# A change to a kernel

A Trainium2 kernel in Tile for eight cores. Each change is traced through the code before it is run; then its result is given, and at the end why.

## The inputs

From the reference program:

~~~python
D_MODEL = 1024
BATCH = 1
SEQ = 2048
DEPTH = 1
CHUNK = 64
D_MIX = D_MODEL
HEAD_DIM = 64
N_HEADS_A = 8
N_HEADS_B = 8
D_A = N_HEADS_A * HEAD_DIM
D_B = N_HEADS_B * HEAD_DIM
SG_BLOCK = 128
Q_BLOCK = 128
D_FF = 2816
CONV_W = 3
EPS = 1e-6
D_IN = 2 * D_A + 3 * D_B + N_HEADS_B
kernel_name = "hymba_gmlp_fox_convffn"
_drawn_inputs = setup_float32
def setup_float32(seed: int = 0) -> dict:
    key = jax.random.key(0)
    ks = jax.random.split(key, 14)
    L = DEPTH
    nrm = jax.random.normal
    return {
        "x": nrm(ks[0], (BATCH, SEQ, D_MODEL), jnp.float32),
        "norm_mix_g": 1.0 + 0.02 * nrm(ks[1], (L, D_MODEL), jnp.float32),
        "w_in": nrm(ks[2], (L, D_MODEL, D_IN), jnp.float32) * D_MODEL ** -0.5,
        "f_bias": 3.0 + 0.5 * nrm(ks[3], (L, N_HEADS_B), jnp.float32),
        "sg_ln_g": 1.0 + 0.02 * nrm(ks[4], (L, N_HEADS_A, HEAD_DIM), jnp.float32),
        "sg_w": nrm(ks[5], (L, N_HEADS_A, SG_BLOCK, SG_BLOCK), jnp.float32) * SG_BLOCK ** -0.5,
        "sg_b": 1.0 + 0.1 * nrm(ks[6], (L, N_HEADS_A, SG_BLOCK), jnp.float32),
        "w_out": nrm(ks[7], (L, D_MIX, D_MODEL), jnp.float32) * D_MIX ** -0.5,
        "norm_ffn_g": 1.0 + 0.02 * nrm(ks[8], (L, D_MODEL), jnp.float32),
        "w_up": nrm(ks[9], (L, D_MODEL, 2 * D_FF), jnp.float32) * D_MODEL ** -0.5,
        "w_conv": nrm(ks[10], (L, CONV_W, 2 * D_FF), jnp.float32) * CONV_W ** -0.5,
        "b_conv": 0.02 * nrm(ks[11], (L, 2 * D_FF), jnp.float32),
        "w_down": nrm(ks[12], (L, D_FF, D_MODEL), jnp.float32) * D_FF ** -0.5,
        "norm_final_g": 1.0 + 0.02 * nrm(ks[13], (D_MODEL,), jnp.float32),
    }
def setup_float32(seed=0):
    import zlib
    import numpy as np
    out = dict(_drawn_inputs(seed))
    spreads = {}
    factors = {'norm_mix_g': 3.347,
     'sg_ln_g': 7.966,
     'norm_ffn_g': 12.255,
     'b_conv': 24.799,
     'norm_final_g': 20.645,
     'sg_b': 2.865}
    for name, (base, spread) in spreads.items():
        noise = np.random.default_rng([zlib.crc32(name.encode()), seed]).standard_normal(out[name].shape)
        drawn = base * np.exp(spread * noise) if base else spread * noise
        out[name] = __import__('jax').numpy.asarray(drawn.astype(out[name].dtype))
    for name, factor in factors.items():
        out[name] = (out[name] * factor).astype(out[name].dtype)
    return out
def setup_inputs():
    return {k: jnp.asarray(v).astype(jnp.bfloat16) for k, v in setup_float32(0).items()}
~~~

## The kernel

This version passes the check below.

~~~python
import numpy as np
import concourse.bass as bass
from concourse import mybir
from concourse.kernels.custom_comms.operand import get_peer_info
from concourse.libnrt import PhysicalAddress, logical_to_physical_core_id
BF = mybir.dt.bfloat16
F32 = mybir.dt.float32
AF = mybir.ActivationFunctionType
ALU = mybir.AluOpType
AX = mybir.AxisListType
NEG = -1.0e30
EPS = 1e-6
GROUPS = [list(range(8))]
NJ = 22
HC = 24
def input_shard_spec():
    return {"x": (None, ("core_a", "core_b", "hbm"), None)}
def kernel(tc, ins, outs):
    ET = mybir.EngineType
    with tc.manual_schedule(engines={ET.PE, ET.Activation, ET.DVE, ET.SP}):
        _kernel(tc, ins, outs)
def _kernel(tc, ins, outs):
    nc = tc.nc
    out = outs[0]
    V, S, P, T = nc.vector, nc.scalar, nc.gpsimd, nc.tensor
    SYNC = mybir.DependencyInfo(mybir.DependencyClass.Sync, mybir.DependencyReason.DATA)
    def gate(dma, on):
        tc.add_manual_dep(dma.ins, on.ins.name, SYNC, reason="pace the weight loads")
    cpool_cm = tc.sbuf_pool(name="const", bufs=1)
    cpool = cpool_cm.__enter__()
    big_cm = tc.sbuf_pool(name="big", bufs=1)
    big = big_cm.__enter__()
    WO, LATE, X2 = 45056, 45056 + 16384, 45056 + 16384 + 24576
    xs = cpool.tile([128, 2, 1024], BF, name="xs")
    ident = cpool.tile([128, 128], BF, name="ident")
    mask_ts = cpool.tile([128, 128], BF, name="mask_ts")
    mask_st = cpool.tile([128, 128], BF, name="mask_st")
    w_out = big.tile([128, 8, 1024], BF, name="w_out", offset=WO)
    o_last = big.tile([128, 4, 7, 256], BF, name="o_last", offset=WO)
    w_up = [cpool.tile([128, 8, 2, 256], BF, name=f"w_up{c}") for c in range(8)]
    w_up += [big.tile([128, 8, 2, 256], BF, name=f"w_up{c}", offset=LATE + 8192 * (c - 8)) for c in range(8, 11)]
    x2 = big.tile([128, 2, 1024], F32, name="x2", offset=X2)
    prm_a = cpool.tile([128, 24], F32, name="prm_a")
    prm_b = cpool.tile([128, 88], F32, name="prm_b")
    prm_c = cpool.tile([128, 88], F32, name="prm_c")
    gfin = cpool.tile([128, 1024], BF, name="gfin")
    eps = cpool.tile([128, 1], F32, name="eps")
    mhalf = cpool.tile([128, 1], F32, name="mhalf")
    hm = [[cpool.tile([128, 4, 130], BF, name=f"hm{m}{h}") for h in range(2)] for m in range(2)]
    halo_s = cpool.tile([128, 16], BF, name="halo_s")
    halo_r = cpool.tile([128, 9, 16], BF, name="halo_r")
    w_vf = big.tile([128, 8, 520], BF, name="w_vf", offset=0)
    w_qk = [big.tile([128, 8, 512], BF, name=f"w_qk{w}", offset=8320 + 8192 * w) for w in range(2)]
    w_ua = [big.tile([128, 8, 512], BF, name=f"w_ua{w}", offset=8320 + 16384 + 8192 * w) for w in range(2)]
    PT = [big.tile([128, n * 512], BF, name=f"PT{n}", offset=o)
          for n, o in ((1, 31744), (2, 29696), (3, 26624), (4, 35840), (5, 21504), (6, 15360), (7, 8192), (8, 0))]
    w_dn = [big.tile([128, 2, 1024], BF, name=f"w_dn{c}", offset=4096 * c) for c in range(11)]
    r8 = lambda ap: ap.rearrange("(k p) -> k p", p=128)
    prm_in_a = cpool.tile([24, 128], BF, name="prm_in_a")
    fb = cpool.tile([128, 8], BF, name="fb")
    nc.scalar.dma_start(out=prm_in_a[0:8, :], in_=r8(ins["norm_mix_g"][0]))
    nc.scalar.dma_start(out=fb[:], in_=ins["f_bias"][0].partition_broadcast(128))
    for m in range(2):
        nc.sync.dma_start(out=xs[:, m, :], in_=ins["x"][0, m * 128:(m + 1) * 128, :])
    w_in = ins["w_in"][0].rearrange("(k p) c -> p k c", p=128)
    for h in range(2):
        nc.sync.dma_start(out=w_vf[:, 4 * h:4 * h + 4, :], in_=w_in[:, 4 * h:4 * h + 4, 2048:2568])
    for w in range(2):
        nc.sync.dma_start(out=w_qk[w][:], in_=w_in[:, :, 1024 + 512 * w:1536 + 512 * w])
    for w in (1, 0):
        nc.sync.dma_start(out=w_ua[w][:], in_=w_in[:, :, 512 * w:512 * w + 512])
    pp_cm = tc.psum_pool(name="ps", bufs=1)
    pp = pp_cm.__enter__()
    turn = {"n": 0, "A": 0, "B": 0, "mod": 3}
    def bank(b, name, dt=F32, n=1):
        turn["n"] += 1
        return pp.tile([128, (512 if dt == F32 else 1024) * n], dt, name=f"{name}_{turn['n']}", offset=2048 * b)
    with tc.sbuf_pool(name="st1", bufs=1) as sp:
        def ps_1(name, dt=F32):
            turn["A"] += 1
            return bank((turn["A"] - 1) % turn["mod"], name, dt)
        def ps_2(name, dt=F32):
            turn["B"] += 1
            return bank(3 + 2 * ((turn["B"] - 1) % 2), name, dt, 2)
        def ps_t(name, dt=F32):
            return bank(7, name, dt)
        prm_in_b = sp.tile([88, 128], BF, name="prm_in_b")
        prm_in_c = sp.tile([88, 128], BF, name="prm_in_c")
        sel = sp.tile([128, 2], F32, name="sel")
        ones = sp.tile([128, 128], F32, name="ones")
        negtri = sp.tile([128, 128], F32, name="negtri")
        negone = sp.tile([128, 128], F32, name="negone")
        lng = big.tile([128, 512], BF, name="lng", offset=LATE + 20544)
        sgw = big.tile([128, 8, 128], BF, name="sgw", offset=LATE + 21568)
        S.preload_act_table_set("natural_log_exp_and_others")
        warm = sp.tile([128, 512], BF, name="warm")
        V.memset(ones[:], 1.0)
        V.memset(warm[:], 0.0)
        V.memset(negone[:], -1.0)
        V.memset(eps[:], EPS)
        sel_np = np.zeros((128, 2), np.float32)
        for r0, nr in ((0, 24), (64, 3)):
            sel_np[r0:r0 + nr, 0] = -1.0 * (np.arange(nr) % 3 >= 1)
            sel_np[r0:r0 + nr, 1] = -1.0 * (np.arange(nr) % 3 == 2)
        P.dma_start(out=sel[:], in_=nc.inline_tensor(sel_np, name="sel_tab")[:, :])
        P.affine_select(out=ident[:], in_=ones[:], pattern=[[-1, 128]], compare_op=ALU.is_equal, fill=0.0, base=0,
                        channel_multiplier=1)
        P.affine_select(out=negtri[:], in_=negone[:], pattern=[[1, 128]], compare_op=ALU.is_ge, fill=0.0, base=0,
                        channel_multiplier=-1)
        wps0 = ps_t("warm_ps")
        def warm_up(n):
            for _ in range(n):
                T.matmul(wps0[:, 0:512], lhsT=warm[:, 0:128], rhs=warm[:], start=True, stop=True)
        warm_up(8)
        nc.sync.dma_start(out=lng[:], in_=ins["sg_ln_g"][0].rearrange("h d -> (h d)").partition_broadcast(128))
        nc.sync.dma_start(out=prm_in_b[0:44, :], in_=r8(ins["w_conv"][0, 0]))
        nc.sync.dma_start(out=prm_in_b[44:88, :], in_=r8(ins["w_conv"][0, 1]))
        nc.sync.dma_start(out=prm_in_c[0:44, :], in_=r8(ins["w_conv"][0, 2]))
        nc.sync.dma_start(out=prm_in_c[44:88, :], in_=r8(ins["b_conv"][0]))
        qT = big.tile([128, 2048], BF, name="qT", offset=LATE)
        kT = big.tile([128, 2048], BF, name="kT", offset=LATE + 4096)
        vr = big.tile([128, 16, 65], BF, name="vr", offset=LATE + 8192)
        q_snd = big.tile([64, 8, 256], BF, name="q_snd", offset=LATE + 10272)
        k_snd = big.tile([64, 8, 256], BF, name="k_snd", offset=LATE + 14368)
        c_snd = sp.tile([24, 256], BF, name="c_snd")
        v_snd = big.tile([128, 8, 2, 65], BF, name="v_snd", offset=LATE + 18464)
        pair = lambda x: float(np.array([x * 0x10001], np.uint32).view(np.float32)[0])
        one2, mone2 = pair(0x3F80), pair(0xBF80)
        P.memset(kT[64:128, :].bitcast(F32), 0.0)
        P.memset(qT[64:128, :].bitcast(F32), 0.0)
        P.memset(qT[64:70, :].bitcast(F32), one2)
        P.memset(kT[96:97, :].bitcast(F32), mone2)
        P.memset(v_snd[:, :, :, 64:65], 1.0)
        zeros = sp.tile([128, 128], BF, name="zeros")
        V.memset(zeros[:], 0.0)
        V.memset(mhalf[:], -0.5)
        V.memset(halo_r[:, 0, :], 0.0)
        P.affine_select(out=mask_ts[:], in_=zeros[:], pattern=[[-1, 128]], compare_op=ALU.is_ge, fill=NEG, base=0,
                        channel_multiplier=1)
        P.affine_select(out=mask_st[:], in_=zeros[:], pattern=[[1, 128]], compare_op=ALU.is_ge, fill=NEG, base=0,
                        channel_multiplier=-1)
        P.dma_start(out=sgw[:], in_=ins["sg_w"][0].rearrange("h t s -> t h s"))
        P.dma_start(out=prm_in_a[8:16, :], in_=r8(ins["norm_ffn_g"][0]))
        P.dma_start(out=prm_in_a[16:24, :], in_=ins["sg_b"][0])
        junk = sp.tile([128, 1024], BF, name="junk")
        ss = sp.tile([128, 2], F32, name="ss")
        rs = sp.tile([128, 2], F32, name="rs")
        xn = sp.tile([128, 2, 1024], BF, name="xn")
        hT = sp.tile([128, 8, 256], BF, name="hT")
        tpa = ps_1("tpa", BF)
        T.transpose(tpa[:, 0:8], prm_in_a[0:8, :], ident[0:8, 0:8])
        ssb = sp.tile([128, 2], F32, name="ssb")
        def squares(m, c):
            S.activation(out=junk[:, 0:c], in_=xs[:, m, 0:c], func=AF.Square, accum_out=ss[:, m:m + 1])
            V.tensor_tensor_reduce(out=xn[:, m, c:1024], in0=xs[:, m, c:1024], in1=xs[:, m, c:1024], scale=1.0 / 1024,
                                   scalar=EPS, op0=ALU.mult, op1=ALU.add, accum_out=ssb[:, m:m + 1])
        def rstd(m):
            S.activation(out=rs[:, m:m + 1], in_=ss[:, m:m + 1], func=AF.Ln, bias=ssb[:, m:m + 1], scale=1.0 / 1024)
            S.activation(out=rs[:, m:m + 1], in_=rs[:, m:m + 1], func=AF.Exp, scale=-0.5)
        tps = []
        def turned(m):
            tps.append(ps_2("tpx", BF))
            for k in range(8):
                T.transpose(tps[m][:, k * 128:(k + 1) * 128], xn[:, m, k * 128:(k + 1) * 128], ident[:])
        def to_hT(m, k0, k1):
            V.tensor_tensor(
                out=hT[:, k0:k1, m * 128:m * 128 + 128],
                in0=tps[m][:, 128 * k0:128 * k1].rearrange("p (k t) -> p k t", k=k1 - k0),
                in1=prm_a[:, k0:k1].unsqueeze(2).to_broadcast([128, k1 - k0, 128]),
                op=ALU.mult,
            )
        squares(0, 512)
        rstd(0)
        squares(1, 768)
        for h in range(2):
            V.tensor_scalar(out=xn[:, 0, 512 * h:512 * h + 512], in0=xs[:, 0, 512 * h:512 * h + 512], scalar1=rs[:, 0:1],
                            scalar2=None, op0=ALU.mult)
        V.tensor_copy(out=prm_a[:, 0:8], in_=tpa[:, 0:8])
        turned(0)
        rstd(1)
        S.activation(out=xn[:, 1, :], in_=xs[:, 1, :], func=AF.Copy, scale=rs[:, 1:2])
        warm_up(2)
        for k in range(0, 8, 2):
            to_hT(0, k, k + 2)
        ls = sp.tile([128, 2, 8], F32, name="ls")
        fa = sp.tile([128, 2, 8], F32, name="fa")
        fe = sp.tile([128, 2, 8], F32, name="fe")
        fps = ps_1("fps")
        vps = ps_2("vps")
        for m in range(2):
            for k in range(8):
                T.matmul(vps[:, m * 512:(m + 1) * 512], lhsT=hT[:, k, m * 128:(m + 1) * 128], rhs=w_vf[:, k, 0:512],
                         start=(k == 0), stop=(k == 7))
                if m == 0 and k == 3:
                    turned(1)
                    to_hT(1, 0, 4)
                    for x in range(4, 8):
                        S.activation(out=hT[:, x, 128:256], in_=tps[1][:, x * 128:(x + 1) * 128], func=AF.Copy,
                                     scale=prm_a[:, x:x + 1])
            for k in range(8):
                T.matmul(fps[:, m * 8:m * 8 + 8], lhsT=hT[:, k, m * 128:(m + 1) * 128], rhs=w_vf[:, k, 512:520],
                         start=(k == 0), stop=(k == 7))
        V.tensor_tensor(out=fa[:], in0=fps[:, 0:16].rearrange("p (m h) -> p m h", m=2),
                        in1=fb[:].unsqueeze(1).to_broadcast([128, 2, 8]), op=ALU.add)
        S.activation(out=fe[:], in_=fa[:], func=AF.Abs)
        S.activation(out=fe[:], in_=fe[:], func=AF.Exp, scale=-1.0)
        S.activation(out=fe[:], in_=fe[:], func=AF.Ln, bias=1.0)
        V.scalar_tensor_tensor(out=ls[:], in0=fa[:], scalar=0.0, in1=fe[:], op0=ALU.min, op1=ALU.subtract)
        ls3 = sp.tile([128, 2, 8, 3], F32, name="ls3")
        for m in range(2):
            for e in range(2):
                V.tensor_copy(out=ls3[:, m, 4 * e:4 * e + 4, :],
                              in_=ls[:, m, :].rearrange("p (c e) -> p c e", e=2)[:, :, e].unsqueeze(2).to_broadcast([128, 4, 3]))
        for m in range(2):
            for e in range(2):
                S.copy(out=v_snd[:, 4 * e:4 * e + 4, m, 0:64],
                       in_=vps[:, m * 512:(m + 1) * 512].rearrange("p (c e d) -> p e c d", e=2, d=64)[:, e])
        ch = sp.tile([24, 256], BF, name="ch")
        cm = sp.tile([24, 256], BF, name="cm")
        r1 = sp.tile([24, 256], F32, name="r1")
        def decay():
            cps = ps_1("cps")
            l0 = ls3[:, 0].rearrange("p h a -> p (h a)")
            l1 = ls3[:, 1].rearrange("p h a -> p (h a)")
            T.matmul(cps[0:24, 0:128], lhsT=l0, rhs=negtri[:], start=True, stop=True)
            T.matmul(cps[0:24, 128:256], lhsT=l0, rhs=negone[:], start=True, stop=False)
            T.matmul(cps[0:24, 128:256], lhsT=l1, rhs=negtri[:], start=False, stop=True)
            V.tensor_copy(out=ch[:], in_=cps[0:24, 0:256])
            V.scalar_tensor_tensor(out=r1[:], in0=ch[:], scalar=sel[0:24, 0:1], in1=cps[0:24, 0:256], op0=ALU.mult, op1=ALU.add)
            V.tensor_copy(out=cm[:], in_=r1[:])
            V.scalar_tensor_tensor(out=c_snd[:], in0=cm[:], scalar=sel[0:24, 1:2], in1=r1[:], op0=ALU.mult, op1=ALU.add)
        for w, snd in ((0, q_snd), (1, k_snd)):
            scl = 0.125 if w == 0 else 1.0
            for cp in range(2):
                ps = ps_1("qkps")
                for c in range(2):
                    for k in range(8):
                        T.matmul(ps[:, c * 256:(c + 1) * 256],
                                 lhsT=w_qk[w][:, k, (2 * cp + c) * 128:(2 * cp + c + 1) * 128],
                                 rhs=hT[:, k, :], start=(k == 0), stop=(k == 7))
                for e in range(2):
                    src = ps[64 * e:64 * e + 64, :].rearrange("p (c t) -> p c t", c=2)
                    dst = snd[:, 4 * e + 2 * cp:4 * e + 2 * cp + 2, :]
                    if cp == 0:
                        S.activation(out=dst, in_=src, func=AF.Copy, scale=scl)
                    else:
                        V.tensor_scalar(out=dst, in0=src, scalar1=scl, scalar2=None, op0=ALU.mult)
                if w == 0 and cp == 0:
                    decay()
        with tc.collective(replica_groups=GROUPS, shared_outs=[qT[0:64, :], kT[0:64, :], kT[67:70, :], vr[:]], sems=3) as cc:
            s_c, s_qk, s_v = cc.sems
            n_c = cc.remote_dma_broadcast_einops(
                kT[67:70, :].rearrange("p (r t) -> p r t", r=8), c_snd[:], remote_sem=s_c, rearrange="R (S a) t -> S a R t")
            nv = cc.remote_dma_broadcast_einops(
                vr[:].rearrange("p (r m) d -> p r (m d)", r=8), v_snd[:].rearrange("p s m d -> p s (m d)"),
                remote_sem=s_v, rearrange="R p S f -> S p R f")
            n = cc.remote_dma_broadcast_einops(
                qT[0:64, :].rearrange("p (r t) -> p r t", r=8), q_snd[:], remote_sem=s_qk, rearrange="R p S f -> S p R f")
            n += cc.remote_dma_broadcast_einops(
                kT[0:64, :].rearrange("p (r t) -> p r t", r=8), k_snd[:], remote_sem=s_qk, rearrange="R p S f -> S p R f")
            cc.wait_inc(s_c, n_c, acquire=[kT[67:70, :]])
            cc.wait_inc(s_qk, n, acquire=[qT[0:64, :], kT[0:64, :]])
            cc.wait_inc(s_v, nv, acquire=[vr[:]])
        nmz = sp.tile([128, 16, 98], BF, name="nmz")
        P.memset(nmz[:].rearrange("p i c -> p (i c)").bitcast(F32), 0.0)
        u = sp.tile([128, 2, 512], BF, name="u")
        va = big.tile([128, 2, 512], F32, name="va", offset=X2)
        cen = big.tile([128, 2, 512], F32, name="cen", offset=X2 + 4096)
        vn = sp.tile([128, 2, 512], BF, name="vn")
        ua_ps = {}
        def ua(half, dst, m, k0=0, k1=8):
            if k0 == 0:
                ua_ps[half, m] = ps_2("uaps")
            ps = ua_ps[half, m]
            for k in range(k0, k1):
                T.matmul(ps[:, 0:512], lhsT=hT[:, k, m * 128:(m + 1) * 128], rhs=w_ua[half][:, k, :],
                         start=(k == 0), stop=(k == 7))
            if k1 == 8:
                S.activation(out=dst[:, m, :], in_=ps[:, 0:512], func=AF.Gelu)
        hv = lambda t: t[:].rearrange("p m (h d) -> p (m h) d", d=64)
        mu = sp.tile([128, 16], F32, name="mu")
        var = sp.tile([128, 16], F32, name="var")
        wT = sp.tile([128, 8, 128], BF, name="wT")
        pre = sp.tile([128, 8], F32, name="pre")
        tot = sp.tile([128, 8], F32, name="tot")
        selr = sp.tile([128, 128], F32, name="selr")
        oh = sp.tile([128, 8], BF, name="oh")
        om = sp.tile([128, 8], BF, name="om")
        o1 = sp.tile([128, 8], F32, name="o1")
        ol2 = sp.tile([128, 8, 2], BF, name="ol2")
        P.memset(pre[:], 0.0)
        P.memset(selr[64:70, :], 1.0)
        P.memset(selr[64:67, :], 0.0)
        def offsets():
            V.tensor_copy(out=tot[64:70, :], in_=kT[64:70, :].rearrange("p (r t) -> p r t", r=8)[:, :, 255])
            V.tensor_tensor_scan(out=pre[64:70, 1:8], data0=ones[64:70, 0:7], data1=tot[64:70, 0:7], initial=0.0,
                                 op0=ALU.mult, op1=ALU.add)
            ops = ps_1("ops")
            T.matmul(ops[:, 0:8], lhsT=selr[64:70, :], rhs=pre[64:70, :], start=True, stop=True)
            r3 = slice(64, 67)
            V.tensor_copy(out=oh[r3, :], in_=ops[r3, 0:8])
            V.scalar_tensor_tensor(out=o1[r3, :], in0=oh[r3, :], scalar=sel[r3, 0:1], in1=ops[r3, 0:8], op0=ALU.mult, op1=ALU.add)
            V.tensor_copy(out=om[r3, :], in_=o1[r3, :])
            for e in range(2):
                V.scalar_tensor_tensor(out=ol2[r3, :, e], in0=om[r3, :], scalar=sel[r3, 1:2], in1=o1[r3, :],
                                       op0=ALU.mult, op1=ALU.add)
            V.tensor_copy(out=kT[r3, :].bitcast(F32).rearrange("p (r t) -> p r t", r=8),
                          in_=ol2[r3].rearrange("p r e -> p (r e)").bitcast(F32).unsqueeze(2).to_broadcast([3, 8, 128]))
        part = big.tile([128, 16, 32], F32, name="part", offset=33792)
        def head_sums(dst):
            src, w = hv(va), 32
            while w > 1:
                P.tensor_tensor(out=part[:, :, 0:w], in0=src[:, :, 0:w], in1=src[:, :, w:2 * w], op=ALU.add)
                src, w = part, w // 2
            P.tensor_tensor(out=dst[:], in0=part[:, :, 0], in1=part[:, :, 1], op=ALU.add)
        ua(1, va, 0)
        offsets()
        ua(1, va, 1)
        def conv_prm():
            tpb = ps_1("tpb", BF)
            T.transpose(tpb[:, 0:88], prm_in_b[:], ident[0:88, 0:88])
            T.transpose(tpb[:, 128:216], prm_in_c[:], ident[0:88, 0:88])
            T.transpose(tpb[:, 256:280], prm_in_a[:], ident[0:24, 0:24])
            V.tensor_copy(out=prm_a[:, 8:24], in_=tpb[:, 264:280])
            V.tensor_copy(out=prm_b[:], in_=tpb[:, 0:88])
            V.tensor_copy(out=prm_c[:], in_=tpb[:, 128:216])
        conv_prm()
        def sg_cen():
            head_sums(mu)
            P.tensor_scalar(out=mu[:], in0=mu[:], scalar1=1.0 / 64, scalar2=None, op0=ALU.mult)
            P.tensor_tensor(out=hv(cen), in0=hv(va), in1=mu[:].unsqueeze(2).to_broadcast([128, 16, 64]), op=ALU.subtract)
        def sg_sq():
            P.tensor_tensor(out=va[:], in0=cen[:], in1=cen[:], op=ALU.mult)
        def sg_gain(x):
            m, c = x // 2, slice(256 * (x % 2), 256 * (x % 2) + 256)
            P.tensor_tensor(out=cen[:, m, c], in0=cen[:, m, c], in1=lng[:, c], op=ALU.mult)
        def sg_var():
            head_sums(var)
        def sg_vn():
            S.activation(out=var[:], in_=var[:], func=AF.Ln, bias=eps[:], scale=1.0 / 64)
            S.activation(out=var[:], in_=var[:], func=AF.Exp, scale=-0.5)
            P.tensor_tensor(out=hv(vn), in0=hv(cen), in1=var[:].unsqueeze(2).to_broadcast([128, 16, 64]), op=ALU.mult)
        def sg_wT():
            tpw = ps_t("tpw", BF)
            for h in range(8):
                T.transpose(tpw[:, h * 128:(h + 1) * 128], sgw[:, h, :], ident[:])
            S.copy(out=wT[:].rearrange("p h t -> p (h t)"), in_=tpw[:])
            P.memset(wT[64:128, :, 0:64], 0.0)
        o_snd = sp.tile([128, 16, 64], BF, name="o_snd")
        reduces = []
        pm_of, ov_of, rec_of, p2_of = {}, {}, {}, {}
        def p1_chunk(g, i, b0, b1):
            if g not in pm_of:
                pm_of[g] = sp.tile([128, 2, 4], F32, name="pm", tag="pm", bufs=3)
            ps = ps_1("p1")
            n = (b1 - b0) * 128
            diag = b1 == i + 1
            T.matmul(ps[:, 0:n], lhsT=qT[:, i * 128:(i + 1) * 128], rhs=kT[:, b0 * 128:b1 * 128], start=True, stop=not diag)
            if diag:
                T.matmul(ps[:, n - 128:n], lhsT=ident[:], rhs=mask_ts[:], start=False, stop=True)
            r = V.tensor_reduce(out=pm_of[g][:, i % 2, b0 // 4:b0 // 4 + 1], in_=ps[:, 0:n], axis=AX.X, op=ALU.max)
            reduces.append((n, r))
        def p1_max(g):
            V.tensor_reduce(out=nmz[:, 2 * g:2 * g + 2, 96], in_=pm_of[g][:, :, 0:g // 2 + 1], axis=AX.X, op=ALU.max)
        def rowmax(g):
            tr = ps_1("tr")
            for il in range(2):
                T.matmul(tr[0:97, il * 128:il * 128 + 128], lhsT=nmz[:, 2 * g + il, 0:97], rhs=ident[:], start=True, stop=True)
            V.tensor_copy(out=qT[96:97, g * 256:(g + 1) * 256], in_=tr[96:97, 0:256])
        def p2_half(g, c, h, x):
            if h == 0:
                p2_of[g, c] = bank(3 + 2 * x, "p2", n=2)
            ps = p2_of[g, c]
            pt = PT[g]
            q0 = g * 256
            n = 512 * h
            for b in range(4 * c + 2 * h, 4 * c + 2 * h + 2):
                diag = b >= 2 * g
                w = 128 if b == 2 * g + 1 else 256
                T.matmul(ps[:, n:n + w], lhsT=kT[:, b * 128:(b + 1) * 128], rhs=qT[:, q0 + 256 - w:q0 + 256],
                         start=True, stop=not diag)
                if diag:
                    T.matmul(ps[:, n:n + 128], lhsT=ident[:], rhs=mask_st[:], start=False, stop=True)
                n += w
            if h == 1 or 4 * c + 2 == 2 * g + 2:
                S.activation(out=pt[:, c * 1024:c * 1024 + n], in_=ps[:, 0:n], func=AF.Exp)
                return n
            return 0
        in_t = lambda g: g > 3 or g in (0, 2)
        def pv_part(g, il, b0, b1):
            pt = PT[g]
            if g not in ov_of:
                ov_of[g] = bank(7 if in_t(g) else 2, "ov")
            ov = ov_of[g]
            i = 2 * g + il
            for b in range(b0, b1):
                o0 = b * 256 + (il * 128 if b < 2 * g + 1 else 0)
                T.matmul(ov[:, il * 65:il * 65 + 65], lhsT=pt[:, o0:o0 + 128], rhs=vr[:, b, :], start=(b == 0), stop=(b == i))
        def pv_rec(g):
            rec_of[g] = sp.tile([128, 2], F32, name="rec", tag="rec", bufs=2)
            V.reciprocal(out=rec_of[g][:], in_=ov_of[g][:, 0:130].rearrange("p (i d) -> p i d", i=2)[:, :, 64])
        def pv_norm(g):
            V.tensor_tensor(out=o_snd[:, 2 * g:2 * g + 2, :],
                            in0=ov_of[g][:, 0:130].rearrange("p (i d) -> p i d", i=2)[:, :, 0:64],
                            in1=rec_of[g][:].unsqueeze(2).to_broadcast([128, 2, 64]), op=ALU.mult)
        def attention(extra):
            p1 = [(g, i, b0, min(b0 + 4, i + 1)) for g in range(7, -1, -1) for i in (2 * g, 2 * g + 1) for b0 in range(0, i + 1, 4)]
            p2 = [(g, c, h) for g in range(7, -1, -1) for c in range((2 * g + 5) // 4) for h in range(2) if 4 * c + 2 * h < 2 * g + 2]
            pv = [(g, il, b0, min(b0 + 4, 2 * g + il + 1)) for g in range(7, -1, -1) for il in range(2)
                  for b0 in range(0, 2 * g + il + 1, 4)]
            pe = dve = act = pool = 0.0
            a_free, b_free = [0.0, 0.0, 0.0], [0.0, 0.0]
            ready_q, ready_p, normed, ov_at, later = {}, {}, {8: 0.0}, {}, []
            left = lambda lst, g: sum(1 for x in lst if x[0] == g)
            hop = 110
            INF = 1e12
            mixed = []
            fill = extra["fill"]
            trq = []
            while p1 or p2 or pv:
                cand = []
                if p1:
                    cand.append((min(a_free) + hop, 1))
                if trq:
                    cand.append((max(trq[0][1], min(a_free) + hop), 0))
                if p2:
                    g, c, h = p2[0]
                    if h:
                        t = 0.0
                    elif g in ready_q:
                        t = max(ready_q[g], min(b_free) + hop)
                    else:
                        t = INF
                    cand.append((t, 3))
                if pv:
                    g = pv[0][0]
                    if g not in ready_p or (g <= 3 and p1):
                        t = INF
                    elif g > 3:
                        t = max(ready_p[g], normed[g + 1]) if g + 1 in normed else INF
                    else:
                        t = max([ready_p[g]] + [normed[x] for x in (g + 2,) if x in normed and x < 8]) if g == 3 or g + 2 in normed else INF
                    cand.append((t, 2))
                now = [k for t, k in cand if t <= pe]
                if now:
                    k = min(now, key=lambda k: {0: 0, 1: 1, 2: 3, 3: 2 if act < pe + 250 else 4}[k])
                else:
                    t, k = min(cand + [(x[0], 9) for x in later])
                    assert t < INF
                    pe0, pe = pe, max(pe, t)
                for it in sorted([x for x in later if x[0] <= pe], key=lambda x: x[0]):
                    later.remove(it)
                    it[1](it[0])
                if not now and len(mixed) == 3 and fill and turn["mod"] == 2:
                    while fill and pe0 + 263 <= t + 100:
                        fill.pop(0)()
                        pe0 += 263
                    pe = max(pe, pe0)
                if k == 9:
                    continue
                if k == 0:
                    g, _ = trq.pop(0)
                    rowmax(g)
                    pe += 132
                    dve = max(dve, pe + hop) + 335
                    a_free[a_free.index(min(a_free))] = dve
                    ready_q[g] = dve + hop
                elif k == 1:
                    g, i, b0, b1 = p1.pop(0)
                    n = (b1 - b0) * 128
                    pe += n * 0.52 + (66 if b1 == i + 1 else 0)
                    x = a_free.index(min(a_free))
                    dve = max(dve, pe + hop) + 67 + 1.042 * n
                    a_free[x] = dve
                    p1_chunk(g, i, b0, b1)
                    lf = left(p1, g)
                    if not lf:
                        p1_max(g)
                        dve += 80
                        def mix(t, x):
                            nonlocal pe, dve
                            turn["mod"] = 2
                            extra["mix", x]()
                            mixed.append(x)
                            pe = max(pe, t) + (270 if x < 2 else 540)
                            dve = max(dve, pe + hop) + (1100 if x < 2 else 700)
                            if x < 2:
                                later.append((dve + (hop if x else -500), lambda t: mix(t, x + 1)))
                        trq.append((g, dve + hop))
                        if g == 0:
                            later.append((dve + hop, lambda t: mix(t, 0)))
                    if (g, lf) in extra:
                        tp, ta, td = extra[g, lf]()
                        pe += tp
                        if td:
                            dve = max(dve, pe + hop) + td
                        if ta:
                            act = max(act, pe + hop) + ta
                elif k == 3:
                    g, c, h = p2.pop(0)
                    if h == 0:
                        bx = b_free.index(min(b_free))
                        b_free[bx] = INF
                    n = p2_half(g, c, h, bx)
                    pe += (2 * 133) if 4 * c + 2 * h < 2 * g else 4 * 66 + 66
                    if n:
                        act = max(act, pe + hop) + 52 + n / 1.2
                        b_free[bx] = act
                    if not left(p2, g):
                        ready_p[g] = act + hop
                else:
                    g, il, b0, b1 = pv.pop(0)
                    if g == 3:
                        ov_at[g] = 2
                        a_free[2] = INF
                    pv_part(g, il, b0, b1)
                    pe += (b1 - b0) * 34
                    if not left(pv, g):
                        def rec(t, g=g):
                            nonlocal dve
                            pv_rec(g)
                            dve = max(dve, t) + 77
                            later.append((dve + hop, lambda t, g=g: norm(t, g)))
                        def norm(t, g):
                            nonlocal dve
                            pv_norm(g)
                            dve = max(dve, t) + 205
                            normed[g] = dve + hop
                        later.append((pe + hop, rec))
            while later:
                it = min(later, key=lambda x: x[0])
                later.remove(it)
                it[1](it[0])
            for f in fill:
                f()
        outa = sp.tile([128, 2, 512], BF, name="outa")
        mix_s = sp.tile([128, 2, 4, 128], BF, name="mix_s")
        mix_o = [sp.tile([128, 4, 128], BF, name=f"mix_o{m}") for m in range(2)]
        wps = {}
        def proj(m, nn, k0, k1):
            c = slice(nn * 512, nn * 512 + 512)
            for k in range(k0, k1):
                T.matmul(wps[m, nn][:], lhsT=mix_s[:, m, k, :] if k < 4 else mix_o[m][:, k - 4, :], rhs=w_out[:, k, c],
                         start=False, stop=(k == 7))
        def pre(m, nn, k):
            if k < 0:
                if (m, nn) == (1, 0):
                    load_early()
                wps[m, nn] = bank((3, 0)[m] + nn, "wps")
                T.matmul(wps[m, nn][:], lhsT=ident[:], rhs=xs[:, m, nn * 512:nn * 512 + 512], start=True, stop=False)
            else:
                proj(m, nn, k, k + 1)
        def sg_mix(hh):
            mx = ps_1("mx")
            for h in range(4):
                T.matmul(mx[:, h * 128:(h + 1) * 128], lhsT=wT[:, 4 * hh + h, :],
                         rhs=vn[:, :, 64 * (4 * hh + h):64 * (4 * hh + h) + 64], start=True, stop=True)
            for h4 in range(4):
                h = 4 * hh + h4
                V.scalar_tensor_tensor(
                    out=outa[:, :, 64 * h:64 * h + 64], in0=mx[:, h4 * 128:(h4 + 1) * 128].rearrange("p (m d) -> p m d", m=2),
                    scalar=prm_a[:, 16 + h:17 + h], in1=u[:, :, 64 * h:64 * h + 64], op0=ALU.add, op1=ALU.mult)
        def sg_out():
            tp = ps_1("tpo", BF)
            for m in range(2):
                for k in range(4):
                    T.transpose(tp[:, m * 512 + k * 128:m * 512 + (k + 1) * 128], outa[:, m, k * 128:(k + 1) * 128], ident[:])
            for m in range(2):
                V.tensor_copy(out=mix_s[:, m].rearrange("p k t -> p (k t)"), in_=tp[:, m * 512:m * 512 + 512])
        def ex(f, pe_cost, act_cost, dve_cost=0):
            f()
            return pe_cost, act_cost, dve_cost
        def u_part(x):
            ua(0, u, x // 4, 2 * (x % 4), 2 * (x % 4) + 2)
            if x == 7:
                S.preload_act_table_set("natural_log_exp_and_others")
        extra = {(7, 7 - x): lambda x=x: ex(lambda: u_part(x), 530, (0, 0, 0, 478, 0, 0, 0, 478 + 1283)[x]) for x in range(8)}
        sg_cen()
        extra[6, 4] = lambda: ex(sg_sq, 0, 0)
        for x, at in enumerate(((6, 3), (6, 2), (6, 1), (6, 0))):
            extra[at] = lambda x=x: ex(lambda: sg_gain(x), 0, 0)
        extra[6, 6] = lambda: ex(sg_wT, 530, 904)
        extra[5, 5] = lambda: ex(sg_var, 0, 0)
        extra[4, 3] = lambda: ex(sg_vn, 0, 450)
        extra["mix", 0] = lambda: sg_mix(0)
        extra["mix", 1] = lambda: sg_mix(1)
        extra["mix", 2] = lambda: sg_out()
        up_g = ins["w_up"][0].rearrange("(k p) (a c) -> p k a c", p=128, a=2)
        dn = ins["w_down"][0].rearrange("(j p) c -> p j c", p=128)
        wo = ins["w_out"][0].rearrange("(k p) c -> p k c", p=128)
        early = [(w_out[:, 2 * h:2 * h + 2, :], wo[:, 2 * h:2 * h + 2, :]) for h in range(2)]
        wb = ins["w_out"][0, 512:1024, :].rearrange("(j s e d) c -> e s d j c", s=2, e=2, d=64)
        early += [(w_out[64 * s2:64 * s2 + 64, 4 + 2 * e:6 + 2 * e, :], wb[e, s2]) for e in range(2) for s2 in range(2)]
        ups = [[(w_up[c][:, :, a, :], up_g[:, :, a, 256 * c:256 * c + 256]) for a in range(2)] for c in range(11)]
        n_early = 5
        for c in range(n_early):
            early += ups[c]
        def load_early():
            total = sum(cst for cst, _ in reduces)
            acc, marks = 0, []
            for cst, r in reduces:
                marks.append((acc / total, r))
                acc += cst
            for li, (dst, src) in enumerate(early):
                d = nc.sync.dma_start(out=dst, in_=src)
                gate(d, [r for f, r in marks if f <= 0.85 * li / len(early)][-1])
        extra["fill"] = [lambda nn=nn, k=k: pre(1, nn, k) for nn in range(2) for k in range(-1, 4)]
        attention(extra)
        S.preload_act_table_set("silu_and_others")
        o_rcv = sp.tile([128, 2, 8, 64], BF, name="o_rcv")
        with tc.collective(replica_groups=GROUPS, shared_outs=[o_rcv[:]], sems=1) as cc:
            (s_o,) = cc.sems
            n = cc.remote_dma_broadcast_einops(
                o_rcv[:], o_snd[:].rearrange("p (s m) d -> p s m d", s=8), remote_sem=s_o, rearrange="R p S m d -> S p m R d")
            cc.wait_inc(s_o, n, acquire=[o_rcv[:]])
        ss2 = [[sp.tile([128, 1], F32, name=f"ss2{m}{h}") for h in range(2)] for m in range(2)]
        rs2 = [sp.tile([128, 1], F32, name=f"rs2{m}") for m in range(2)]
        gffn = sp.tile([128, 512], BF, name="gffn")
        P.dma_start(out=gffn[:], in_=ins["norm_ffn_g"][0, 0:512].partition_broadcast(128))
        xm = [[big.tile([128, 512], BF, name=f"xm{m}{h}", offset=40960 + 1024 * (2 * m + h)) for h in range(2)] for m in range(2)]
        tph = {}
        def square(m, nn):
            S.activation(out=junk[:, 0:512], in_=wps[m, nn][:], func=AF.Square, scale=1.0 / 32, accum_out=ss2[m][nn][:])
            if nn == 0:
                P.tensor_scalar(out=ss2[m][0][:], in0=ss2[m][0][:], scalar1=EPS, scalar2=None, op0=ALU.add)
            else:
                P.tensor_tensor(out=ss2[m][0][:], in0=ss2[m][0][:], in1=ss2[m][1][:], op=ALU.add)
                P.tensor_tensor(out=rs2[m][:], in0=ss2[m][0][:], in1=mhalf[:, 0:1], op=ALU.pow)
        def normed(m):
            V.scalar_tensor_tensor(out=xm[m][0][:], in0=wps[m, 0][:], scalar=rs2[m][:, 0:1], in1=gffn[:], op0=ALU.mult, op1=ALU.mult)
            S.activation(out=xm[m][1][:], in_=wps[m, 1][:], func=AF.Copy, scale=rs2[m][:, 0:1])
        def flip(m, halves=(0, 1)):
            for h in halves:
                if m == 0:
                    tph[0, h] = bank(5, "tph0", BF) if h == 0 else tph[0, 0][:, 512:1024]
                else:
                    tph[1, h] = bank((2, 7)[h], "tph1", BF)
                for k in range(4):
                    T.transpose(tph[m, h][:, k * 128:(k + 1) * 128], xm[m][h][:, k * 128:(k + 1) * 128], ident[:])
        def gained(m):
            S.copy(out=hm[m][0][:, :, 2:130], in_=tph[m, 0][:, 0:512].rearrange("p (k t) -> p k t", k=4))
            V.tensor_tensor(out=hm[m][1][:, :, 2:130], in0=tph[m, 1][:, 0:512].rearrange("p (k t) -> p k t", k=4),
                            in1=prm_a[:, 12:16].unsqueeze(2).to_broadcast([128, 4, 128]), op=ALU.mult)
        rest = [lambda nn=nn, k=k: pre(0, nn, k) for nn in range(2) for k in range(-1, 4)]
        rest.pop(0)()
        tpo = [bank((6, 5)[m], "tpo2", BF) for m in range(2)]
        for m in (1, 0):
            for k in range(4):
                T.transpose(tpo[m][:, k * 128:(k + 1) * 128], o_rcv[:, m, 2 * k:2 * k + 2, :].rearrange("p r d -> p (r d)"), ident[:])
        arrive = V.tensor_copy(out=mix_o[1][:].rearrange("p k t -> p (k t)"), in_=tpo[1][:, 0:512])
        S.copy(out=mix_o[0][:].rearrange("p k t -> p (k t)"), in_=tpo[0][:, 0:512])
        rest.pop(0)()
        rest.pop(0)()
        for nn in range(2):
            proj(1, nn, 4, 8)
        square(1, 0)
        square(1, 1)
        for f in rest[0:2]:
            f()
        proj(0, 0, 4, 8)
        square(0, 0)
        normed(1)
        for f in rest[2:]:
            f()
        flip(1)
        proj(0, 1, 4, 8)
        gained(1)
        square(0, 1)
        for nn in range(2):
            V.tensor_copy(out=x2[:, 1, nn * 512:nn * 512 + 512], in_=wps[1, nn][:])
        normed(0)
        for nn in range(2):
            S.copy(out=x2[:, 0, nn * 512:nn * 512 + 512], in_=wps[0, nn][:])
        for h in range(2):
            P.tensor_copy(out=halo_s[:, 8 * h:8 * h + 8].rearrange("p (k t) -> p k t", k=4), in_=hm[1][h][:, :, 128:130])
        with tc.collective(replica_groups=GROUPS, shared_outs=[halo_r[:]], sems=1) as cc:
            (s_h,) = cc.sems
            n = cc.remote_dma_broadcast_einops(halo_r[:, 1:9, :], halo_s[:], remote_sem=s_h, repeat="R p f -> S p R f")
            cc.wait_inc(s_h, n, acquire=[halo_r[:]])
        dns = [(w_dn[c][:], dn[:, 2 * c:2 * c + 2, :]) for c in range(11)]
        nc.sync.dma_start(out=gfin[:], in_=ins["norm_final_g"][:].partition_broadcast(128))
        late = dns[0:4]
        for c in range(n_early, 11):
            late += ups[c] + ([dns[c - 1]] if c - 1 >= 4 else [])
        late.append(dns[10])
        for li, (dst, src) in enumerate(late):
            d = nc.sync.dma_start(out=dst, in_=src)
            if li == 0:
                gate(d, arrive)
    pid = nc.vector.partition_id()
    pid_sp = nc.sync.partition_id()
    def to_first(cc, pieces):
        for arm in tc.SwitchCoreId([mybir.EngineType.Pool]):
            rank = arm.logical % 8
            core = lambda r: PhysicalAddress.from_phys(
                logical_to_physical_core_id(arm.logical - rank + r, arm.node_id_4), node_id=arm.node_id_4)
            if rank:
                info = get_peer_info(arm.pa, core(0))
                for sem, dst, src in pieces:
                    cc.remote_dma(dst[:, rank - 1, :], src, remote_sem=sem, pid=info.peer_pid,
                                  routing_id=info.peer_routing_id, dma_engine_mask=info.peer_dma_mask)
            else:
                total = sum(bin(get_peer_info(core(r), core(0)).peer_dma_mask).count("1") for r in range(1, 8))
                cc.wait_entry_barrier(synchronizes=[dst for _, dst, _ in pieces])
                for sem, dst, _ in pieces:
                    cc.wait_inc(sem, total, acquire=[dst])
    with tc.sbuf_pool(name="ffn", bufs=1, reuse_waits="tile") as fp:
        accs = {}
        acts = {}
        def up_mm(ps, m, j, a, c0, c1):
            for k in range(8):
                T.matmul(ps[:, c0:c1], lhsT=w_up[j // 2][:, k, a, (j % 2) * 128:(j % 2) * 128 + 128],
                         rhs=hm[m][k // 4][:, k % 4, c0:c1], start=(k == 0), stop=(k == 7))
        def up_one(m, j, a, c0, pss):
            if m and j % 4 > 1:
                pss.append(pss[0][:, 256:512] if a else bank((6, 5)[j % 4 - 2], "up"))
            else:
                pss.append(bank((2, 7, 0, 1)[2 * (j % 2) + a], "up"))
            up_mm(pss[a], m, j, a, c0, 130)
        def up_all(m, j, c0):
            pss = []
            for a in range(2):
                up_one(m, j, a, c0, pss)
            return pss
        def up(m, j, pss, prev):
            ys, zs = [], []
            for a in range(2):
                c = a * NJ + j
                y = fp.tile([128, 128], F32, name=f"y{a}", tag=f"y{a}", bufs=3)
                S.activation(out=y[:], in_=pss[a][:, 2:130], func=AF.Identity, bias=prm_c[:, 44 + c:45 + c], scale=prm_c[:, c:c + 1])
                ys.append(y)
            if prev is not None:
                gate_up(*prev)
            for a in range(2):
                c = a * NJ + j
                V.scalar_tensor_tensor(out=ys[a][:], in0=pss[a][:, 1:129], scalar=prm_b[:, 44 + c:45 + c], in1=ys[a][:],
                                       op0=ALU.mult, op1=ALU.add)
            for a in range(2):
                c = a * NJ + j
                z = fp.tile([128, 128], BF if a else F32, name=f"z{a}", tag=f"z{a}", bufs=3)
                V.scalar_tensor_tensor(out=z[:], in0=pss[a][:, 0:128], scalar=prm_b[:, c:c + 1], in1=ys[a][:], op0=ALU.mult, op1=ALU.add)
                zs.append(z)
            return zs
        def gate_up(m, j, zs):
            sg = fp.tile([128, 128], BF, name="sg", tag="sg", bufs=3)
            S.activation(out=sg[:], in_=zs[0][:], func=AF.Silu)
            at = fp.tile([128, 128], BF, name="at", tag="at", bufs=18)
            P.tensor_tensor(out=at[:], in0=sg[:], in1=zs[1][:], op=ALU.mult)
            acts[m, j] = at
        def down(m, j, part):
            c0, n, b = ((0, 512, 5 - 2 * m), (512, 512, 6 - 2 * m), (512, 256, 6), (768, 256, 3))[part]
            if j == 0:
                accs[m, part] = bank(b, "acc")
            T.matmul(accs[m, part][:, 0:n], lhsT=acts[m, j][:], rhs=w_dn[j // 2][:, j % 2, c0:c0 + n],
                     start=(j == 0), stop=(j == NJ - 1))
        def finish(m):
            x3 = fp.tile([128, 1024], F32, name="x3", tag="x3", bufs=1)
            jk = fp.tile([128, 1024], BF, name="jk", tag="jk", bufs=1)
            sf = fp.tile([128, 4], F32, name="sf", tag="sf", bufs=2)
            sm = fp.tile([128, 1], F32, name="sm", tag="sm", bufs=2)
            y = fp.tile([128, 1024], BF, name="yo", tag="yo", bufs=2)
            o3 = out[0].rearrange("(r m p) c -> m p r c", m=2, p=128)[m]
            def add(c):
                i = c.start // 256
                acc, c0 = (accs[m, i // 2], 512 * (i // 2)) if m or i < 2 else (accs[0, i], 256 * i)
                V.tensor_tensor(out=x3[:, c], in0=acc[:, c.start - c0:c.stop - c0], in1=x2[:, m, c], op=ALU.add)
            def square(i, c):
                S.activation(out=jk[:, c], in_=x3[:, c], func=AF.Square, scale=1.0 / 32, accum_out=sf[:, i:i + 1])
            def bias():
                P.tensor_scalar(out=sf[:, 0:1], in0=sf[:, 0:1], scalar1=EPS, scalar2=None, op0=ALU.add)
            def scale(n):
                for i in range(1, n):
                    P.tensor_tensor(out=sf[:, 0:1], in0=sf[:, 0:1], in1=sf[:, i:i + 1], op=ALU.add)
                P.tensor_tensor(out=sm[:], in0=sf[:, 0:1], in1=mhalf[:, 0:1], op=ALU.pow)
            q = lambda i: slice(256 * i, 256 * i + 256)
            if m == 0:
                xg = fp.tile([128, 1024], F32, name="xg")
                gained = lambda eng, c: eng.tensor_tensor(out=xg[:, c], in0=x3[:, c], in1=gfin[:, c], op=ALU.mult)
                for i in range(4):
                    add(q(i))
                    square(i, q(i))
                    if i == 0:
                        gained(P, q(0))
                        bias()
                    elif i == 2:
                        gained(P, q(2))
                for i in (1, 3):
                    gained(V, q(i))
                scale(4)
                for i in (0, 2, 1, 3):
                    if i == 2:
                        S.activation(out=y[:, q(i)], in_=xg[:, q(i)], func=AF.Copy, scale=sm[:, 0:1])
                    else:
                        V.tensor_scalar(out=y[:, q(i)], in0=xg[:, q(i)], scalar1=sm[:, 0:1], scalar2=None, op0=ALU.mult)
                pieces = [(0, 0, 64), (0, 64, 128), (1, 0, 128), (2, 0, 128), (3, 0, 64), (3, 64, 128)]
                to_first(fcc, [(fcc.sems[n], o_last[p0:p1, i], y[p0:p1, q(i)]) for n, (i, p0, p1) in enumerate(pieces)])
                with tc.If(pid_sp == 0):
                    nc.sync.dma_start(out=o3[:, 0, :], in_=y[:])
                    for i, p0, p1 in pieces:
                        nc.sync.dma_start(out=o3[p0:p1, 1:8, q(i)], in_=o_last[p0:p1, i])
                return
            def gain(i):
                P.tensor_tensor(out=x3[:, q(i)], in0=x3[:, q(i)], in1=gfin[:, q(i)], op=ALU.mult)
            def mul(i):
                P.tensor_scalar(out=y[:, q(i)], in0=x3[:, q(i)], scalar1=sm[:, 0:1], scalar2=None, op0=ALU.mult)
            def send():
                to_first(fcc, [(fcc.sems[6], o_first[:], y[:])])
                with tc.If(pid_sp == 0):
                    nc.sync.dma_start(out=o3[:, 0, :], in_=y[:])
                    nc.sync.dma_start(out=o3[:, 1:8, :], in_=o_first[:])
            pcs = [lambda: add(q(0))] + [lambda i=i: (add(q(i)), square(i - 1, q(i - 1)), gain(i - 1)) for i in range(1, 4)]
            pcs += [lambda: (square(3, q(3)), gain(3), bias()), lambda: scale(4)]
            return pcs + [lambda i=i: mul(i) for i in range(4)] + [send]
        def halo():
            for h in range(2):
                V.tensor_copy(out=hm[0][h][:, :, 0:2],
                              in_=halo_r[:, :, 8 * h:8 * h + 8].rearrange("p r f -> p r f")[:, bass.ds(pid, 1), :].rearrange("p r (k t) -> p (r k) t", k=4))
        def edge():
            e = bank(3, "edge")
            for h in range(2):
                for k in range(4):
                    T.matmul(e[:, 8 * h + 2 * k:8 * h + 2 * k + 2], lhsT=xm[0][h][:, k * 128:(k + 1) * 128], rhs=ident[:, 126:128],
                             start=True, stop=True)
            S.copy(out=hm[1][0][:, :, 0:2], in_=e[:, 0:8].rearrange("p (k t) -> p k t", k=4))
            V.tensor_tensor(out=hm[1][1][:, :, 0:2], in0=e[:, 8:16].rearrange("p (k t) -> p k t", k=4),
                            in1=prm_a[:, 12:16].unsqueeze(2).to_broadcast([128, 4, 2]), op=ALU.mult)
        o_first = fp.tile([128, 7, 1024], BF, name="o_first")
        fcc_cm = tc.collective(replica_groups=GROUPS, shared_outs=[o_last[:], o_first[:]], sems=7)
        fcc = fcc_cm.__enter__()
        steps = [(m, j) for m in (1, 0) for j in range(NJ)]
        pend, done = [], False
        nd, nq, prev = 0, 0, None
        for x, (m, j) in enumerate(steps):
            if x == NJ - 6:
                halo()
            if x == 0:
                pss = [up_all(1, jj, HC) for jj in range(3)] + [[]]
                up_one(1, 3, 0, HC, pss[3])
                edge()
                up_one(1, 3, 1, HC, pss[3])
                for jj in range(4):
                    for a in range(2):
                        up_mm(pss[jj][a], 1, jj, a, 0, HC)
            zs = up(m, j, pss[x] if x < 4 else up_all(m, j, 0), prev)
            while nd <= x - max(4, 3 + x // 11):
                m_, j_ = steps[nd]
                for part in (0, 1) if m_ else (0, 2):
                    down(m_, j_, part)
                nd += 1
            if x >= NJ + 10:
                for _ in range(2):
                    if nq < nd - NJ:
                        down(0, nq, 3)
                        nq += 1
            prev = (m, j, zs)
            if x == 9:
                flip(0)
                gained(0)
            if nd >= NJ and not done:
                done = True
                pend = finish(1)
            if pend:
                pend.pop(0)()
        gate_up(*prev)
        for part, j in [(0, j) for j in range(nd - NJ, NJ - 1)] + [(3, j) for j in range(nq, nd - NJ)]:
            down(0, j, part)
        for j in range(nd - NJ, nd - NJ + 3):
            down(0, j, 2)
        down(0, NJ - 1, 0)
        for part, j0 in ((2, nd - NJ + 3), (3, max(nq, nd - NJ))):
            for j in range(j0, NJ):
                down(0, j, part)
        finish(0)
        fcc_cm.__exit__(None, None, None)
    pp_cm.__exit__(None, None, None)
    big_cm.__exit__(None, None, None)
    cpool_cm.__exit__(None, None, None)
~~~

## The check

Each version is built for the chip and then run in the instruction-level simulator with its race detector on. The run must end, and the outputs must be finite and agree with the reference within bounds. A version can fail by a data race, a semaphore race, a deadlock, NaN or inf, wrong values, a read of memory that it has not written, or a refusal by the build. The simulator fills memory that was never written with NaN and refuses most reads of bytes that still belong to an earlier tile. Tile gives a tile its slot at its first write; tiles of one tag take their slots in the order in which the code first writes them, while other ready work may be reordered; a deadlock over slots is found when the kernel is built.

## Change 1, to the kernel above

~~~diff
--- before.py
+++ after.py
@@ -159,13 +159,14 @@
             S.activation(out=rs[:, m:m + 1], in_=rs[:, m:m + 1], func=AF.Exp, scale=-0.5)
         tps = []
         def turned(m):
-            tps.append(ps_2("tpx", BF))
+            turn["B"] += 1
+            tps.append([bank(3 + h, "tpx", BF) for h in range(2)])
             for k in range(8):
-                T.transpose(tps[m][:, k * 128:(k + 1) * 128], xn[:, m, k * 128:(k + 1) * 128], ident[:])
+                T.transpose(tps[m][k // 4][:, k % 4 * 128:k % 4 * 128 + 128], xn[:, m, k * 128:(k + 1) * 128], ident[:])
         def to_hT(m, k0, k1):
             V.tensor_tensor(
                 out=hT[:, k0:k1, m * 128:m * 128 + 128],
-                in0=tps[m][:, 128 * k0:128 * k1].rearrange("p (k t) -> p k t", k=k1 - k0),
+                in0=tps[m][k0 // 4][:, 128 * (k0 % 4):128 * (k0 % 4 + k1 - k0)].rearrange("p (k t) -> p k t", k=k1 - k0),
                 in1=prm_a[:, k0:k1].unsqueeze(2).to_broadcast([128, k1 - k0, 128]),
                 op=ALU.mult,
             )
@@ -195,7 +196,7 @@
                     turned(1)
                     to_hT(1, 0, 4)
                     for x in range(4, 8):
-                        S.activation(out=hT[:, x, 128:256], in_=tps[1][:, x * 128:(x + 1) * 128], func=AF.Copy,
+                        S.activation(out=hT[:, x, 128:256], in_=tps[1][1][:, x % 4 * 128:x % 4 * 128 + 128], func=AF.Copy,
                                      scale=prm_a[:, x:x + 1])
             for k in range(8):
                 T.matmul(fps[:, m * 8:m * 8 + 8], lhsT=hT[:, k, m * 128:(m + 1) * 128], rhs=w_vf[:, k, 512:520],
@@ -782,9 +783,7 @@
                     if i == 0:
                         gained(P, q(0))
                         bias()
-                    elif i == 2:
-                        gained(P, q(2))
-                for i in (1, 3):
+                for i in range(1, 4):
                     gained(V, q(i))
                 scale(4)
                 for i in (0, 2, 1, 3):
~~~

### Trace

1. The diff, hunk by hunk.
 - Hunk 1a, `turned(m)`: one two-bank tile from `ps_2("tpx", BF)` becomes a list of two one-bank tiles from `bank(3 + h, "tpx", BF)`; `turn["B"]` is bumped by hand. PSUM banks 3 and 4; transposes index `k // 4` and `k % 4`.
 - Hunk 1b, `to_hT`: `in0` picks `tps[m][k0 // 4]` and columns `128 * (k0 % 4)` onward.
 - Hunk 2: the ScalarE copies for `x` in 4..7 read `tps[1][1]` at `x % 4 * 128`.
 - Hunk 3, `finish(0)`: `gained` for quarter 2 moves from GpSimd inside the loop to VectorE after it; buffers `xg`, `x3`, `gfin`.

2. Bank sequence. `ps_2` bumps B, then calls `bank(3 + 2 * ((turn["B"] - 1) % 2), name, dt, 2)`. Before: `turned(0)` has B=1, bank 3; `vps` has B=2, bank 5; `turned(1)` has B=3, bank 3; `uaps` follow with B=4 (bank 5), B=5 (bank 3). After: `turned(0)` bumps B to 1 and hard-codes 3 and 4; `vps` takes B=2, banks 5 and 6; `turned(1)` bumps B to 3 and uses 3 and 4; the first `uaps` is still B=4. Are the hard-coded banks right for both calls? Both have odd B, so the formula gives 3 in both. `vps`, which is mid-accumulation during `turned(1)`, stays in 5 and 6. No clash.

3. Size and names. `bank` builds `[128, 1024 * 1]` in BF, 2048 bytes, at offsets 6144 and 8192. Each is exactly one bank, and together they cover the 4096 bytes of the old tile. `turn["n"]` rises for each, so names stay distinct. Names changing number has no reader, since nothing looks a bank up by its number.

4. Transposes by hand. k=0: tile 0, columns 0:128. k=3: tile 0, 384:512. k=4: tile 1, 0:128. k=7: tile 1, 384:512. Input `xn[:, m, k*128:...]` and `ident` are unchanged; input and output are both BF, as a transpose needs. The Trainium skill's PSUM page says a 2-byte transpose writes slots in pairs and clears the bank's bits; each output here has 128 unit-step elements from a 4-byte boundary, so each lands at its address, and nothing in banks 3 or 4 is accumulating. Legal.

5. Reads in `to_hT`. `for k in range(0, 8, 2): to_hT(0, k, k + 2)` gives (0,2): tile 0, 0:256; (2,4): tile 0, 256:512; (4,6): tile 1, 0:256; (6,8): tile 1, 256:512. No call straddles k=4. `to_hT(1, 0, 4)` gives tile 0, 0:512. The rearrange with `k=k1 - k0` sees 256 or 512 columns, giving 2 or 4 groups of 128, equal to the output and to the broadcast `prm_a[:, k0:k1]`. One PSUM tensor input, the other in SBUF. Every column read was written in step 4.

6. ScalarE reads. x=4 reads `tps[1][1]` 0:128, x=5 128:256, x=7 384:512. Block x was transposed to tile x // 4 = 1, column x % 4 * 128. It goes to `hT[:, x, 128:256]` with gain `prm_a[:, x:x + 1]`, so data and gain match. Columns 512:1024 of both tiles are never written and never read.

7. Bank conflicts. Could VectorE and ScalarE, or TensorE and VectorE, now meet in one bank? In `turned(1)` VectorE reads only bank 3 and ScalarE only bank 4, as separate tensors. TensorE may write bank 4 while VectorE reads bank 3; the PSUM page says different banks run clean. Inside one tile, for example `to_hT(0, 0, 2)` against transposes of k=2 and 3, Tile tracks the bank and orders the pair as it did in the single tile. Closed.

8. Reuse of the banks. `turned(1)` claims bank 3 over `tps[0][0]` and bank 4 over `tps[0][1]`. Their last readers are `to_hT(0, 2, 4)` and `to_hT(0, 6, 8)` on VectorE. Both precede `turned(1)` in the code, and the releases depend on all accessors, so TensorE waits on them. Later `ua` with B=5 makes a two-bank tile on 3 and 4, overlapping two old tiles rather than one. Is a new tile over two older ones tracked? The kernel has that form: `w_up8` at `LATE`, 8192 bytes, lies over `qT` and `kT` of 4096 each, by explicit offsets. That instance is in SBUF; releases are per tile, so the PSUM claim waits on both. Its readers, VectorE `to_hT(1, 0, 4)` and the four ScalarE copies, come earlier in code order.

9. Deadlock under `manual_schedule`. TensorE order: eight transposes of m=0, matmuls k=0..3 of m=0, then `turned(1)`. Those matmuls need `hT[:, 0:4, 0:128]` from VectorE, and `turned(1)` needs bank 3 and 4 releases from VectorE and `xn[:, 1]` from ScalarE. VectorE's four `to_hT(0, ...)` need only `turned(0)` and `prm_a`; ScalarE's copy into `xn[:, 1]` needs `rs` and `xs`, and comes after VectorE's write to `xn[:, 1]` in `squares(1, 768)`. No edge points back to `turned(1)` or anything after it. No cycle.

10. `finish(0)` order. For i=0..3: VectorE `add(q(i))`, ScalarE `square`; at i=0 GpSimd does `gained(P, q(0))` and `bias()`. Then VectorE does `gained` for 1, 2, 3. Quarters of `xg`: 0 by GpSimd, 1, 2, 3 by VectorE; all four are written. Was quarter 2 left out or done twice? `range(1, 4)` covers it exactly once and the `elif` is gone.

11. Readers of `xg`. `for i in (0, 2, 1, 3)`: i=0 VectorE reads GpSimd's quarter; i=2 is ScalarE `activation` on `xg[:, q(2)]`, whose producer is now VectorE; Tile tracks that read after write and gives ScalarE the wait. VectorE is at that point past all three products, so ScalarE's wait resolves. `x3[:, q(2)]` comes from VectorE's own `add`, tracked with a semaphore by Tile, which matters since DRAIN does not make same-engine reads safe.

12. Legality and side effects of the moved product. VectorE `tensor_tensor` with F32 `x3` and BF `gfin`, F32 out, in SBUF, all starting at partition 0: the form already used for quarters 1 and 3, and inputs in the same quadrant cannot be the hanging kind. Removing one GpSimd instruction takes no explicit wait with it; `sm` still depends on `scale(4)` and `bias()` through `sf`. The arithmetic is one fp32 multiply either way.

13. Weighing. No fault was found. The riskiest new access is the pair of one-bank tiles at banks 3 and 4 and their index split, especially the ScalarE reads from `tps[1][1]`; `T.transpose(tps[m][k // 4][:, k % 4 * 128:...` writes exactly those columns, and the manual `turn["B"] += 1` keeps `vps` and `uaps` on their banks. The forecast is a pass.

Verdict before the run: it passes the check (chance of passing: 96 in 100).

### Result

The version passed the check.

## Why change 1 passed

A near version deadlocked:

~~~text
concourse.bass_interp.DeadlockException: Deadlock detected!
Tile tpx_7_275 (needed by I-277, InstMatmult from kernel.py::165) is waiting for a slot of tag 'offset=10240 bytes=2048 bufs=1 align_bytes=32' of pool 'ps' (bufs=1); live tiles on the bytes of that tag's free slots: vps_6_270.
If tiles on the same bytes must be live at the same time, give one of them other bytes, for example with offset= or a larger ring window.
Core 0, ins I-278, InstMatmult from kernel.py::165 deadlocked waiting for instruction I-277, InstMatmult from kernel.py::165 to start in instruction I-278
[cut]
~~~

From that version to this one:

~~~diff
--- before.py
+++ after.py
@@ -161,5 +161,5 @@
         def turned(m):
             turn["B"] += 1
-            tps.append([bank(3 + 2 * m + h, "tpx", BF) for h in range(2)])
+            tps.append([bank(3 + h, "tpx", BF) for h in range(2)])
             for k in range(8):
                 T.transpose(tps[m][k // 4][:, k % 4 * 128:k % 4 * 128 + 128], xn[:, m, k * 128:(k + 1) * 128], ident[:])
~~~

The risky place is `turned(1)`, which TensorE runs inside the `vps` accumulation, at `if m == 0 and k == 3:`. At that moment `vps` holds banks 5 and 6: `turn["B"] += 1` brought B to 1 in `turned(0)`, so `ps_2("vps")` takes B=2, `3 + 2 * 1`, two banks.

`bank(3 + h, "tpx", BF)` ignores `m`, so the second call takes banks 3 and 4 again. Their earlier owners are the `turned(0)` tiles, whose last readers, the four `to_hT(0, k, k + 2)`, stand before the matmuls and wait for nothing later. Those bytes come free.

The near version had `3 + 2 * m + h`, which for `m = 1` gives banks 5 and 6. Its message names the first of them: `tpx_7_275` wants offset 10240, which is 2048 × 5, and the live tile there is `vps_6_270`. `vps` is released only after its remaining matmuls and the `S.copy` into `v_snd`. Those matmuls include the `m = 1` ones, which read `hT[:, k, 128:256]`, made from `tps[1]`. So the tile waits for `vps` and `vps` waits for the tile.

The rule, from the message, is that a tile gets its bytes only when no live tile holds them.

The move of quarter 2 of `xg` to VectorE leaves each quarter written once.

On a chip. No chip run of this version is shown, and a pass in the simulator leaves that open.

The trace in hindsight. The forecast was right. Step 2 decides it: `vps` in banks 5 and 6 while `turned(1)` takes 3 and 4, "No clash"; step 8 adds that the `turned(0)` readers come earlier, and step 9 that no cycle forms. Recounted, these hold: B is 1, 2, 3, 4, and bank 5 is byte 10240, as the near version's message shows.

Step 8 drew its precedent for a tile over two older ones from SBUF, and assumed that the PSUM claim by the later `uaps` waits on both; the pass shows that the claim goes through, but not that it alone orders the reuse, since the `m = 1` matmuls of `vps`, earlier on TensorE, already wait for those readers through `hT`. The pass also settles the column split of steps 4 to 6 and the `xg` order of steps 10 and 11 in the simulator only.

To carry over. When a PSUM tile with a fixed offset is split or moved, list the tiles still live on those banks at its first write, and check that none of them needs, before it can be released, the new tile's data or, under `manual_schedule`, an instruction written after that first write on the same engine.
